# A change to a kernel

A Trainium2 kernel in raw Bass. Each change is traced through the code before it is run; then its result is given, and at the end why.

## The inputs

From the reference program:

~~~python
D_MODEL = 1024
BATCH = 1
SEQ = 1024
DEPTH = 2
BLOCK = 128
ROPE_THETA = 500000.0
ROPE_FRACTION = 4
EPS = 1e-6
CONV_CH = 512
CONV_K = 3
DIFF_HEADS = 4
DIFF_DK = 64
DIFF_DV = 128
SWA_Q_HEADS = 16
SWA_KV_HEADS = 4
SWA_HEAD_DIM = 64
SWA_WINDOW = 128
MEM_LEN = 256
XATTN_HEADS = 4
XATTN_HEAD_DIM = 128
N_GROUPS = 4
EXPERTS_PER_GROUP = 8
N_EXPERTS = N_GROUPS * EXPERTS_PER_GROUP
TOP_K = 2
EXPERT_HIDDEN = 512
A_IN = 3 * CONV_CH
DIFF_QK = DIFF_HEADS * 2 * DIFF_DK
B_IN = 2 * DIFF_QK + DIFF_HEADS * DIFF_DV
HYB_IN = A_IN + B_IN
HYB_OUT = CONV_CH + DIFF_HEADS * DIFF_DV
SWA_QW = SWA_Q_HEADS * SWA_HEAD_DIM
SWA_KVW = SWA_KV_HEADS * SWA_HEAD_DIM
SWA_IN = SWA_QW + 2 * SWA_KVW
XATTN_W = XATTN_HEADS * XATTN_HEAD_DIM
kernel_name = "hybrid_conv_diffattn_swa_sink_xmem_hmoe"
_drawn_inputs = setup_inputs
def setup_inputs(seed: int = 0) -> dict:
    key = jax.random.key(seed)
    ks = iter(jax.random.split(key, 32))
    n_even = (DEPTH + 1) // 2
    n_odd = DEPTH // 2
    f32 = jnp.float32
    def nrm(shape, scale):
        return jax.random.normal(next(ks), shape, f32) * scale
    def gain(shape):
        return 1.0 + 0.05 * jax.random.normal(next(ks), shape, f32)
    D = D_MODEL
    return {
        "x": nrm((BATCH, SEQ, D), 1.0),
        "mem": nrm((BATCH, MEM_LEN, D), 1.0),
        "mem_norm": gain((D,)),
        "mem_w_kv": nrm((D, 2 * XATTN_W), D ** -0.5),
        "norm_mix": gain((DEPTH, D)),
        "norm_xattn": gain((DEPTH, D)),
        "norm_ffn": gain((DEPTH, D)),
        "hyb_w_in": nrm((n_even, D, HYB_IN), D ** -0.5),
        "hyb_conv_w": nrm((n_even, CONV_K, CONV_CH), CONV_K ** -0.5),
        "diff_lambda": nrm((n_even, 4, DIFF_DK), 0.1),
        "diff_subln": gain((n_even, DIFF_DV)),
        "hyb_w_out": nrm((n_even, HYB_OUT, D), HYB_OUT ** -0.5),
        "swa_w_qkv": nrm((n_odd, D, SWA_IN), D ** -0.5),
        "swa_b_qkv": nrm((n_odd, SWA_IN), 0.02),
        "swa_sinks": nrm((n_odd, SWA_Q_HEADS), 0.5),
        "swa_w_out": nrm((n_odd, SWA_QW, D), SWA_QW ** -0.5),
        "swa_b_out": nrm((n_odd, D), 0.02),
        "xattn_w_q": nrm((DEPTH, D, XATTN_W), D ** -0.5),
        "xattn_w_o": nrm((DEPTH, XATTN_W, D), XATTN_W ** -0.5),
        "moe_w_group": nrm((DEPTH, D, N_GROUPS), D ** -0.5),
        "moe_b_group": nrm((DEPTH, N_GROUPS), 0.01),
        "moe_w_router": nrm((DEPTH, D, N_EXPERTS), D ** -0.5),
        "moe_b_router": nrm((DEPTH, N_EXPERTS), 0.01),
        "moe_w_gate_up": nrm((DEPTH, N_EXPERTS, D, 2 * EXPERT_HIDDEN), D ** -0.5),
        "moe_w_down": nrm((DEPTH, N_EXPERTS, EXPERT_HIDDEN, D), EXPERT_HIDDEN ** -0.5),
        "final_norm": gain((D,)),
    }
def setup_inputs(seed=0):
    import zlib
    import numpy as np
    out = dict(_drawn_inputs(seed))
    spreads = {}
    factors = {'norm_xattn': 3.13, 'swa_sinks': 5.827, 'moe_b_group': 3.819, 'moe_b_router': 3.401}
    for name, (base, spread) in spreads.items():
        noise = np.random.default_rng([zlib.crc32(name.encode()), seed]).standard_normal(out[name].shape)
        drawn = base * np.exp(spread * noise) if base else spread * noise
        out[name] = __import__('jax').numpy.asarray(drawn.astype(out[name].dtype))
    for name, factor in factors.items():
        out[name] = (out[name] * factor).astype(out[name].dtype)
    return out
~~~

## The kernel

This version passes the check below. Parts that the changes do not touch are left out, as marked.

~~~python
import math
from contextlib import ExitStack
import concourse.bass as bass
from concourse import mybir
P = 128
ALU = mybir.AluOpType
ACT = mybir.ActivationFunctionType
F32 = mybir.dt.float32
BF16 = mybir.dt.bfloat16
U32 = mybir.dt.uint32
I32 = mybir.dt.int32
AX = mybir.AxisListType.X
D = 1024
S = 1024
KD = D // P
# ... lines 16 to 21 left out
NG, EPG, NE = 4, 8, 32
# ... lines 23 to 45 left out
def build(nc, x, mem, mem_norm, mem_w_kv, norm_mix, norm_xattn, norm_ffn, hyb_w_in, hyb_conv_w,
# ... lines 47 to 50 left out
    with ctx:
        def sb(name, shape, dt=F32):
            return ctx.enter_context(nc.sbuf_tensor(name, shape, dt))
# ... lines 54 to 60 left out
        def loop_sem(name, credit):
            s = sem(name)
            credits.append((s, credit))
            return s
# ... lines 65 to 72 left out
        xs = sb("xs", [P, NB, D])
        hT = sb("hT", [P, KD, S])
        yT = sb("yT", [P, KD, S])
        W = sb("W", [P, 14336])
        prob = sb("prob", [P, 2048])
        probT = sb("probT", [P, 1024])
        qk = sb("qk", [P, 3, S])
# ... lines 80 to 121 left out
        pU = ctx.enter_context(nc.psum_tensor("pU", [P, 512], F32))
        h_dram = nc.dram_tensor("h_rows", [S, D], F32, kind="Internal").ap()
        y_dram = nc.dram_tensor("y_rows", [Y_ROWS, D], F32, kind="Internal").ap()
        slot = [W[:, 1024 * b:1024 * (b + 1)].rearrange("p (k n) -> p k n", k=KD) for b in range(6)]
# ... lines 126 to 416 left out
        def strassen_stream(name, gain, w_ready, rest, bias=None, preload=None, x_ready=None):
# ... lines 418 to 424 left out
            weight_sum = sem(name + "_weight_sum")
# ... lines 426 to 437 left out
            spare = val[:, :] if bias is None else rope[:, 0, :]
# ... lines 439 to 475 left out
            with nc.Block(no_gpsimd_drain=True) as block:
# ... lines 477 to 484 left out
                def _(pool):
                    def token_sums(t):
# ... lines 487 to 495 left out
                        nc.gpsimd.tensor_tensor(a(t, 0, 1), a(t, 0, 1), a(t, 1, 1), ALU.subtract).then_inc(token_sum, 1)
                        nc.gpsimd.tensor_tensor(a(t, 1, 0), a(t, 1, 0), a(t, 0, 0), ALU.subtract).then_inc(token_sum, 1)
# ... lines 498 to 519 left out
                def _(dve):
# ... lines 521 to 562 left out
                    for i in range(2):
                        nc.vector.tensor_tensor(s6[i], wb(0, 0)[:, 2 * i:2 * i + 2, :], wb(0, 1)[:, 2 * i:2 * i + 2, :],
                                                ALU.add).then_inc(weight_sum, 1)
                    dve.wait_ge(weight_sum, 2)
                    nc.vector.tensor_tensor(wb(0, 1), wb(0, 1), wb(1, 1), ALU.subtract).then_inc(weight_sum, 1)
                    for i in range(2):
                        nc.vector.tensor_tensor(s7[i], wb(1, 0)[:, 2 * i:2 * i + 2, :], wb(1, 1)[:, 2 * i:2 * i + 2, :],
                                                ALU.add).then_inc(weight_sum, 1)
                    dve.wait_ge(weight_sum, 5)
                    nc.vector.tensor_tensor(wb(1, 0), wb(1, 0), wb(0, 0), ALU.subtract).then_inc(weight_sum, 1)
                    nc.vector.tensor_tensor(s1[0], wb(0, 0), wb(1, 1), ALU.add).then_inc(weight_sum, 1)
# ... lines 574 to 602 left out
                def _(pe):
# ... lines 604 to 613 left out
                    def product(t, which):
# ... lines 615 to 617 left out
                        if t == 0 and which in W_SUMS:
                            pe.wait_ge(weight_sum, W_SUMS[which])
# ... lines 620 to 644 left out
        def memory_kv(pe, block):
# ... lines 646 to 654 left out
            elif XH <= c < XH + MB:
                m = c - XH
                for k in range(KD):
                    ins = nc.tensor.matmul((pO, pU)[m][:, :], memT[:, k, m * P:(m + 1) * P],
                                           w_out[:, k, 512:1024], start=(k == 0), stop=(k == KD - 1))
                ins.then_inc(mkv_done, 1)
        def keep_memory_kv(act):
            for h in range(XH):
                act.wait_ge(mkv_done, h + 1)
                nc.scalar.activation(memK[:, h, :], (A, B)[h // 2][:, 512 * (h % 2):512 * (h % 2) + MEM], ACT.Copy)
            for m in range(MB):
                act.wait_ge(mkv_done, XH + m + 1)
                nc.scalar.activation(memV[:, m, :], (pO, pU)[m][:, :], ACT.Copy)
        W_Q, W_K, W_V, W_C, W_U, W_B = range(6)
        hyb_col = (1536, 2048, 2560, CONV_CH, 2 * CONV_CH, 0)
        hyb_w_loaded = [sem(f"hyb_w{b}_loaded", keep=True) for b in range(6)]
        def load_first_hybrid(sp):
            for b in range(6):
                sp.dma_start(slot[b], hyb_w_in[0].rearrange("(k p) n -> p k n", p=P)[:, :, hyb_col[b]:hyb_col[b] + P]
                             ).then_inc(hyb_w_loaded[b], 16)
        def hybrid():
            w_in = hyb_w_in[0].rearrange("(k p) n -> p k n", p=P)
            w_loaded = hyb_w_loaded
            qk_product = loop_sem("hyb_qk_product", 7)
            v_product = loop_sem("hyb_v_product", 1)
            row_sum, weight_sum = sem("hyb_row_sum"), loop_sem("hyb_weight_sum", 4)
# ... lines 681 to 688 stand in the diff
            scored = loop_sem("hyb_scores", 16)
            maxed = loop_sem("hyb_max", 16)
            exped = loop_sem("hyb_exp", 16)
            ratio_step = loop_sem("hyb_ratio_step", 16)
            combined = loop_sem("hyb_combined", 8)
# ... lines 694 to 704 left out
            CH = 256
            conv = raw[:, :]
            gu = w_out[:, KD - 1, :]
# ... lines 708 to 711 left out
            raw_k = probT[:, :]
            h11, h12 = hT[:, 0:4, 0:512], hT[:, 0:4, 512:1024]
            h21, h22 = hT[:, 4:8, 0:512], hT[:, 4:8, 512:1024]
            T1, T2, T3, T4 = (xs[:, 2 * i:2 * i + 2, :].rearrange("p a (b n) -> p (a b) n", n=512) for i in range(4))
# ... lines 716 to 724 stand in the diff
                @block.sync
                def _(sp):
# ... lines 727 to 734 stand in the diff
                                sp.wait_ge(qk_product, j * 7 + 7)
                            sp.sem_inc(passed, 1)
                            sp.dma_start(slot[b], w_in[:, :, bass.ds(j * P + hyb_col[b], P)]
                                         ).then_inc(w_loaded[b], 16)
                    wo = hyb_w_out[0].rearrange("(k p) n -> p k n", p=P)
                    sp.dma_start(w_out[:, 0:KD - 1, :], wo[:, 0:KD - 1, :]).then_inc(s_wo[0], 16)
                    sp.wait_ge(qk_product, 7 * 5)
                    for c in range(NB):
                        sp.dma_start(xs[:, c, :], x[0, c * P:(c + 1) * P, :]).then_inc(s_x[c], 16)
                    sp.wait_ge(gated, 4 * 5)
                    sp.dma_start(w_out[:, KD - 1, :], wo[:, KD - 1, :]).then_inc(s_wo[0], 16)
                @block.tensor
                def _(pe):
                    def queries_and_keys(j):
                        def times(bank, w, h):
                            for k in range(4):
                                ins = nc.tensor.matmul(bank, w[:, k, :], h[:, k, :], start=(k == 0), stop=(k == 3))
                            ins.then_inc(qk_product, 1)
                        pe.wait_ge(w_loaded[W_Q], j * 16)
                        pe.wait_ge(w_loaded[W_K], j * 16)
                        times(A[:, 0:512], w11, h11)
                        pe.wait_ge(weight_sum, j * 4 + 1)
                        pe.wait_ge(row_sum, 1)
                        times(B[:, 0:512], S3, T3)
                        pe.wait_ge(weight_sum, j * 4 + 3)
                        pe.wait_ge(row_sum, 2)
                        times(A[:, 512:1024], S2, T2)
                        pe.wait_ge(row_sum, 3)
                        times(B[:, 512:1024], S1, T1)
                        pe.wait_ge(gated, j * 4)
                        times(pU[:, :], w12, h21)
                        pe.wait_ge(o_copied, j * 8)
                        pe.wait_ge(row_sum, 4)
                        times(pO[:, :], w22, T4)
                        pe.wait_ge(weight_sum, j * 4 + 4)
# ... lines 770 to 782 stand in the diff
                        pe.wait_ge(exped, j * 16 + 2 * n)
                        for f in range(0, w, 512):
                            f1 = min(w, f + 512)
                            for m in range(2):
                                half = slice(64 * m, 64 * m + 64)
                                nc.tensor.matmul((A, B)[m][:, f:f1], qk[half, 0, n * P:(n + 1) * P],
                                                 qk[half, 1, f:f1], start=True, stop=f1 != w)
# ... lines 790 to 821 left out
                    with pe.Fori(1, 5) as j:
# ... lines 823 to 827 left out
                        pe.wait_ge(w_loaded[W_V], j * 16)
                        for n in range(NB):
                            for k in range(KD):
                                ins = nc.tensor.matmul(A[:, n * P:(n + 1) * P], hT[:, k, n * P:(n + 1) * P],
                                                       slot[W_V][:, k, :], start=(k == 0), stop=(k == KD - 1))
                        ins.then_inc(v_product, 1)
                        for i in range(FIRST):
                            project_chunk(j, i)
                        pe.wait_ge(rope_step, j * 8 + 8)
# ... lines 837 to 839 left out
                        project_chunk(j, FIRST)
                        for n in range(NB):
                            turn(j, n)
                            if n + 1 < NB:
                                scores(j, n + 1)
                            weigh(j, n)
                            for i in range(BEHIND[n]):
                                project_chunk(j, chunk_at(n) + i)
                    turn_out(5)
# ... lines 849 to 860 stand in the diff
                            act.wait_ge(maxed, j * 16 + 2 * n + m + 1)
                            if m == 0:
                                act.wait_ge(turned0, j * 8 + n)
                                act.wait_ge(combined, j * 8 + n)
                                if n > 4:
# ... lines 866 to 869 left out
                    with act.Fori(1, 5) as j:
                        act.wait_ge(qk_product, j * 7 + 1)
                        act.wait_ge(gated, j * 4)
                        nc.scalar.activation(raw[:, 0:512], A[:, 0:512], ACT.Copy).then_inc(q_kept, 1)
                        for h in range(2):
                            act.wait_ge(o_turned, j * 2 + h + 1)
                            nc.scalar.activation(
                                yT[:, bass.ds(j + 2, 1), 512 * h:512 * h + 512].rearrange("p a n -> p (a n)"),
                                C[:, 512 * h:512 * h + 512], ACT.Copy, scale=subln[:, 0:1]).then_inc(o_stored, 1)
                        act.wait_ge(v_product, j + 1)
                        nc.scalar.activation(val[:, :], A, ACT.Copy).then_inc(v_copied, 1)
                        for i in range(FIRST):
# ... lines 882 to 885 left out
                        c_chunk(j, FIRST)
                        for n in range(NB):
# ... lines 888 to 890 left out
                            nc.scalar.activation(probT[:, 0:w0], C[:, 0:w0], ACT.Copy).then_inc(copied0, 1)
                            if n + 1 < NB:
                                exps(j, n + 1)
                            for i in range(BEHIND[n]):
                                c_chunk(j, chunk_at(n) + i)
                    for h in range(2):
                        act.wait_ge(o_turned, 5 * 2 + h + 1)
                        nc.scalar.activation(yT[:, 7, 512 * h:512 * h + 512], C[:, 512 * h:512 * h + 512],
                                             ACT.Copy, scale=subln[:, 0:1]).then_inc(o_stored, 1)
                @block.gpsimd
                def _(pool):
                    def weight_sums(j):
                        pool.wait_ge(w_loaded[W_Q], j * 16)
# ... lines 904 to 909 stand in the diff
                        pool.wait_ge(weight_sum, j * 4 + 3)
                        nc.gpsimd.tensor_tensor(S4, w12, S2, ALU.subtract).then_inc(weight_sum, 1)
# ... lines 912 to 933 stand in the diff
                            for t in (1, 2):
                                lo = max(c0, t)
                                dve.wait_ge(tapped, j * 12 + 3 * q + t)
                                nc.vector.scalar_tensor_tensor(conv[:, lo:c1], gu[:, lo - t:c1 - t],
# ... lines 938 to 949 stand in the diff
                            dve.wait_ge(exped, j * 16 + 2 * n + m - 1)
                            nc.vector.tensor_reduce(nmax[:, 0, m:m + 1], (A, B)[m][:, 0:(n + 1) * P], AX, ALU.max,
                                                    negate=True).then_inc(maxed, 1)
                    def combine(j, n):
                        w = (n + 1) * P
# ... lines 955 to 963 left out
                    nc.vector.tensor_tensor(T3, h22, h12, ALU.subtract).then_inc(row_sum, 1)
                    dve.wait_ge(row_sum, 1)
                    nc.vector.tensor_tensor(T2, T3, h11, ALU.add).then_inc(row_sum, 1)
                    nc.vector.tensor_tensor(T1, h12, h11, ALU.subtract).then_inc(row_sum, 1)
                    dve.wait_ge(row_sum, 3)
                    nc.vector.tensor_tensor(T4, T2, h21, ALU.subtract).then_inc(row_sum, 1)
                    def sum_products(j):
                        dve.wait_ge(qk_product, j * 7 + 3)
# ... lines 972 to 979 left out
                        dve.wait_ge(qk_product, j * 7 + 4)
# ... lines 981 to 984 left out
                        dve.wait_ge(qk_product, j * 7 + 5)
                        nc.vector.tensor_tensor(raw[:, 0:512], raw[:, 0:512], pU[:, :], ALU.add).then_inc(qk_sum, 1)
                        dve.wait_ge(qk_sum, j * 7 + 3)
                        dve.wait_ge(qk_product, j * 7 + 6)
                        nc.vector.tensor_tensor(raw_k[:, 0:512], raw_k[:, 0:512], pO[:, :],
                                                ALU.subtract).then_inc(qk_sum, 1)
                    def turn_pairs(j, t, src, dst, turned, scale):
                        at = j * 8 + 4 * t
                        dve.sem_inc(passed, 1)
                        nc.vector.stream_shuffle(turned, src, partner).then_inc(rope_step, 1)
                        dve.wait_ge(scored, j * 16)
                        nc.vector.scalar_tensor_tensor(dst, src, scale, rope[:, 0, :], ALU.mult,
                                                       ALU.mult).then_inc(rope_step, 1)
                        dve.wait_ge(rope_step, at + 1)
                        nc.vector.scalar_tensor_tensor(turned, turned, scale, rope[:, 1, :], ALU.mult,
                                                       ALU.mult).then_inc(rope_step, 1)
                        dve.wait_ge(rope_step, at + 3)
                        nc.vector.tensor_tensor(dst, dst, turned, ALU.add).then_inc(rope_step, 1)
                    dve.wait_ge(s_rope, 16)
# ... lines 1004 to 1009 stand in the diff
                                                ALU.add).then_inc(qk_sum, 1)
                        dve.wait_ge(qk_sum, j * 7 + 7)
                        dve.wait_ge(o_turned, j * 2 + 2)
                        turn_pairs(j, 1, raw[:, :], qk[:, 0, :], tmp[:, :], 0.125)
                        for i in range(FIRST):
                            ub_chunk(j, i)
                        dve.wait_ge(rope_step, j * 8 + 8)
                        maxima(j, 0)
                        combine(j, 0)
                        ub_chunk(j, FIRST)
                        for n in range(NB):
# ... lines 1021 to 1030 left out
                            if n + 1 < NB:
                                combine(j, n + 1)
                                for i in range(BEHIND[n]):
                                    ub_chunk(j, chunk_at(n) + i)
# ... lines 1035 to 1037 left out
                        for i in range(BEHIND[NB - 1] - 1):
                            ub_chunk(j, chunk_at(NB - 1) + i)
                        dve.wait_ge(sub_step, j * 4 + 1)
                        nc.vector.tensor_reduce(ssum[:, :], osq, AX, ALU.add).then_inc(sub_step, 1)
                        dve.wait_ge(sub_step, j * 4 + 2)
                        nc.vector.tensor_scalar(msq[:, :], ssum[:, :], 1.0 / P, EPS, ALU.mult,
                                                ALU.add).then_inc(sub_step, 1)
# ... lines 1045 to 1051 stand in the diff
        def win_slot(j, b):
            return own_place if (j, b) == (2, 3) else slot[b % 3]
        def load_window(sp, j, b):
            w_src = swa_w_qkv[0].rearrange("(k p) n -> p k n", p=P)
            if b in (K_, V_):
                c0 = (j - 1) * P + 1024 + 256 * (b - K_)
                sp.dma_start(win_slot(j, b), w_src[:, :, c0:c0 + P]).then_inc(win_w_loaded[b], 16)
            else:
                for h in range(2):
                    c0 = (j - 1) * 512 + 256 * (b // 2) + 64 * (b % 2) + 128 * h
                    sp.dma_start(win_slot(j, b)[:, :, 64 * h:64 * h + 64],
                                 w_src[:, :, c0:c0 + 64]).then_inc(win_w_loaded[b], 16)
# ... lines 1064 to 1066 left out
        def window_attention():
            NS = 2 * NB
            w_loaded = win_w_loaded
# ... lines 1070 to 1073 left out
            rope_step = loop_sem("win_rope_step", 20)
# ... lines 1075 to 1091 left out
            row_sum, weight_sum = sem("win_row_sum"), sem("win_weight_sum")
            h11, h12 = hT[:, 0:4, 0:512], hT[:, 0:4, 512:1024]
            h21, h22 = hT[:, 4:8, 0:512], hT[:, 4:8, 512:1024]
            T1, T2, T3, T4 = (W[:, 6144 + 2048 * i:8192 + 2048 * i].rearrange("p (k n) -> p k n", k=4) for i in range(4))
# ... lines 1096 to 1102 left out
            PAIR_BANKS = ((A[:, 0:512], A[:, 512:1024], B[:, 0:512], B[:, 512:1024], C[:, 0:512], C[:, 512:1024], pO[:, :]),
                          (pU[:, :], A[:, 0:512], A[:, 512:1024], B[:, 0:512], B[:, 512:1024], C[:, 0:512], C[:, 512:1024]))
            PAIR_RAW = ((raw[:, :], prob[:, 0:1024]), (probT[:, :], val[:, :]))
            flat = [W[:, 1024 * b:1024 * (b + 1)] for b in range(6)]
            Q = [qk[:, 0, :], qk[:, 1, :], qk[:, 2, :], flat[3]]
# ... lines 1108 to 1115 left out
            oT = [pO, pU]
# ... lines 1117 to 1119 left out
            def at(j, s):
                return j * NS + s + 1
            place = [(A[:, 0:512], A[:, 512:1024]), (B[:, 0:512], B[:, 512:1024]), (pO[:, :], pU[:, :]),
                     (A[:, 0:512], A[:, 512:1024]), (B[:, 0:512], B[:, 512:1024])]
            def project_block(pe, c):
                for b in range(3):
                    if c == 0:
                        pe.wait_ge(w_loaded[b], 32)
                    for k in range(KD):
                        ins = nc.tensor.matmul(place[b][c // 4][:, (c % 4) * P:(c % 4) * P + P], slot[b][:, k, :],
                                               hT[:, k, c * P:(c + 1) * P], start=(k == 0), stop=(k == KD - 1))
                    if c == NB - 1:
                        ins.then_inc(product[b], 1)
            def on_sync(sp):
                def double_keys(j):
                    sp.wait_ge(rope_step, j * 20 + 20)
# ... lines 1136 to 1149 left out
            def on_tensor(pe):
                def project(j, b):
                    pe.wait_ge(w_loaded[b], j * (16 if b == K_ else 32))
# ... lines 1153 to 1156 left out
                    for n in range(2):
                        for k in range(KD):
                            ins = nc.tensor.matmul(place[b][n], slot[b % 3][:, k, :], hT[:, k, 512 * n:512 * n + 512],
                                                   start=(k == 0), stop=(k == KD - 1))
                    ins.then_inc(product[b], 1)
                def scores(j, s):
# ... lines 1163 to 1165 left out
                    pe.wait_ge(exped, at(j, s - 2))
# ... lines 1167 to 1176 left out
                def turn(j, s):
                    pe.wait_ge(normed, at(j, s))
                    pe.wait_ge(copied, at(j, s - 1))
# ... lines 1180 to 1184 left out
                def weigh(j, s):
                    n, g, nb = s // 2, s % 2, width(s) // P
                    pe.wait_ge(copied, at(j, s))
                    pe.wait_ge(o_stored, at(j, s - 2))
# ... lines 1189 to 1195 left out
                def project_pair(u):
                    a11, a12, a21, a22 = quarters(u)
                    s1, s2, s3, s4 = weight_sums_of(u)
                    for i, (w, h) in enumerate(((a11, h11), (s3, T3), (s2, T2), (s1, T1), (a12, h21), (a22, T4), (s4, h22))):
                        if i == 0:
                            pe.wait_ge(w_loaded[2 * u], 64)
                            pe.wait_ge(w_loaded[2 * u + 1], 64)
                        if i in (1, 2, 3, 6):
                            pe.wait_ge(weight_sum, 4 * u + {1: 1, 2: 3, 3: 3, 6: 4}[i])
# ... lines 1205 to 1219 left out
                def project_second_half():
                    project_pair(0)
                    project_pair(1)
                    pe.wait_ge(w_loaded[K_], 2 * 16)
# ... lines 1224 to 1229 left out
                for j in (1, 2):
# ... lines 1231 to 1240 left out
                    pe.wait_ge(w_loaded[V_], j * 16)
# ... lines 1242 to 1247 left out
                    pe.wait_ge(rope_step, j * 20 + 20)
# ... lines 1249 to 1259 left out
            def on_scalar(act):
                def exps(j, s):
                    w, i = width(s), s % 2
                    act.wait_ge(maxed, at(j, s))
                    act.wait_ge(turned, at(j, s - 3))
                    act.wait_ge(inverted, at(j, s - 2))
# ... lines 1266 to 1269 left out
                    act.wait_ge(sunk, at(j, s))
                    nc.scalar.activation(sinkx[:, 2 + i, :], sinkx[:, i, :], ACT.Exp).then_inc(sunk_e, 1)
                def store(j, s):
                    act.wait_ge(weighed, at(j, s))
                    g, n = s % 2, s // 2
                    nc.scalar.activation(yT[:, bass.ds(4 * (j - 1) + 2 * g, 2), n * P:(n + 1) * P],
                                         oT[s % 2][:, 0:256].rearrange("p (b n) -> p b n", b=2),
                                         ACT.Copy).then_inc(o_stored, 1)
                for j in (1, 2):
                    act.wait_ge(turned, j * NS)
                    if j == 2:
                        for u in range(2):
                            act.wait_ge(pair_product, 7 * u + 1)
                            act.wait_ge(weighed, j * NS)
                            nc.scalar.activation(PAIR_RAW[u][0][:, 0:512], PAIR_BANKS[u][0], ACT.Copy).then_inc(pair_kept, 1)
                    for t in range(5) if j == 1 else (K_,):
                        act.wait_ge(product[t], j + 1)
                        act.wait_ge(rope_step, j * 20 + 4 * t - 2)
# ... lines 1288 to 1294 left out
                    act.wait_ge(rope_step, j * 20 + 20)
# ... lines 1296 to 1303 left out
            def on_gpsimd(pool):
                def weight_sums(u):
                    a11, a12, a21, a22 = quarters(u)
                    s1, s2, s3, s4 = weight_sums_of(u)
                    pool.wait_ge(w_loaded[2 * u], 64)
                    pool.wait_ge(w_loaded[2 * u + 1], 64)
                    nc.gpsimd.tensor_tensor(s3, a11, a21, ALU.subtract).then_inc(weight_sum, 1)
                    pool.wait_ge(weight_sum, 4 * u + 1)
                    nc.gpsimd.tensor_tensor(s1, a21, a22, ALU.add).then_inc(weight_sum, 1)
                    pool.wait_ge(weight_sum, 4 * u + 2)
                    nc.gpsimd.tensor_tensor(s2, s1, a11, ALU.subtract).then_inc(weight_sum, 1)
                    pool.wait_ge(weight_sum, 4 * u + 3)
                    nc.gpsimd.tensor_tensor(s4, a12, s2, ALU.subtract).then_inc(weight_sum, 1)
                pool.wait_ge(product[2], 2)
                nc.gpsimd.tensor_tensor(T3, h22, h12, ALU.subtract).then_inc(row_sum, 1)
                pool.wait_ge(row_sum, 1)
                nc.gpsimd.tensor_tensor(T2, T3, h11, ALU.add).then_inc(row_sum, 1)
                nc.gpsimd.tensor_tensor(T1, h12, h11, ALU.subtract).then_inc(row_sum, 1)
                pool.wait_ge(row_sum, 3)
                nc.gpsimd.tensor_tensor(T4, T2, h21, ALU.subtract).then_inc(row_sum, 1)
                weight_sums(0)
                for j in (1, 2):
                    if j == 2:
                        weight_sums(1)
                    for s in range(NS):
                        w, i = width(s), s % 2
                        pool.wait_ge(inverted, at(j, s))
# ... lines 1331 to 1333 left out
            def on_vector(dve):
                def maxima(j, s):
                    w, i, g = width(s), s % 2, s % 2
                    dve.wait_ge(scored, at(j, s))
                    dve.wait_ge(exped, at(j, s - 2))
                    nc.vector.tensor_reduce(nmax[:, i, :], SC[i][:, :, 0:w], AX, ALU.max,
                                            negate=True).then_inc(max_step, 1)
                    dve.wait_ge(max_step, at(j, s))
# ... lines 1342 to 1344 left out
                    dve.wait_ge(maxed, at(j, s))
                    dve.wait_ge(sunk_e, at(j, s - 2))
# ... lines 1347 to 1349 left out
                def reciprocals(j, s):
                    i = s % 2
                    dve.wait_ge(exped, at(j, s))
                    dve.wait_ge(sunk_e, at(j, s))
                    nc.vector.tensor_tensor(psum_[:, i, :], psum_[:, i, :], sinkx[:, 2 + i, :],
                                            ALU.add).then_inc(summed, 1)
                    dve.wait_ge(summed, at(j, s))
                    dve.wait_ge(normed, at(j, s - 2))
                    nc.vector.reciprocal(rsum[:, i, :], psum_[:, i, :]).then_inc(inverted, 1)
                def rotate(j, n, t, src):
# ... lines 1360 to 1362 left out
                    dve.wait_ge(rope_step, first)
                    dve.sem_inc(passed, 1)
                    nc.vector.stream_shuffle(tmp[:, :], src, partner).then_inc(rope_step, 1)
# ... lines 1366 to 1369 left out
                    ins.then_inc(rope_step, 1)
                    dve.wait_ge(rope_step, first + 1)
                    nc.vector.scalar_tensor_tensor(tmp[:, :], tmp[:, :], scale, rope[:, 1, :], ALU.mult,
                                                   ALU.mult).then_inc(rope_step, 1)
                    dve.wait_ge(rope_step, first + 3)
                    for dst, lo, hi in parts:
                        ins = nc.vector.tensor_tensor(dst[lo:hi, :], dst[lo:hi, :], tmp[lo:hi, :], ALU.add)
                    ins.then_inc(rope_step, 1)
                def sum_pair(u, last):
# ... lines 1379 to 1405 left out
                    nc.vector.scalar_tensor_tensor(qb[:, 0:512], qb[:, 0:512], bb, p4, ALU.add,
                                                   ALU.subtract).then_inc(pair_sum, 1)
                    dve.wait_ge(pair_sum, 7 * u + 6)
                for j in (1, 2):
# ... lines 1410 to 1413 left out
                    else:
# ... lines 1415 to 1421 left out
                        dve.wait_ge(rope_step, j * 20 + 20)
# ... lines 1423 to 1433 left out
                    for s in range(NS):
# ... lines 1435 to 1439 left out
                        dve.wait_ge(turned, at(j, s))
# ... lines 1441 to 1452 left out
        def cross_attention(l):
            name, NS = f"cross{l}", 2 * XH
            chunk = sem(name + "_q_chunk")
# ... lines 1456 to 1629 left out
        class Routing:
# ... lines 1631 to 1683 left out
            def logits(self, pe, i):
                c0, c1 = self.parts[i]
# ... lines 1686 to 1695 left out
            def turn_logits(self, pe, i):
                c0, c1 = self.parts[i]
# ... lines 1698 to 1745 left out
            def keep_logits(self, act, i):
                c0, c1 = self.parts[i]
# ... lines 1748 to 1757 left out
            def rooms(self):
                flat, at = [qk[:, 0:2, :].rearrange("p a n -> p (a n)")], [0]
# ... lines 1760 to 1794 left out
            def choose_group(self, dve, i):
                c0, c1 = self.parts[i]
# ... lines 1797 to 1814 left out
            def choose_experts(self, dve, i):
                c0, c1 = self.parts[i]
# ... lines 1817 to 1827 left out
            def vector(self, dve):
# ... lines 1829 to 1838 left out
                spare, full, lfrom, pick, hop = room(NE), room(NE), room(NE), room(NE), room(NE)
# ... lines 1840 to 2298 left out
def kernel(**inputs):
# ... lines 2300 to 2307 left out
    for name, a in given:
        arrays[f"in_{name}_dram"] = a
        args.append(nc.dram_tensor(f"in_{name}_dram", a.shape, mybir.dt.from_np(a.dtype),
                                   kind="ExternalInput").ap())
# ... lines 2312 to 2315 left out
~~~

## The check

Each version is built for the chip and then run in the instruction-level simulator with its race detector on. The run must end, and the outputs must be finite and agree with the reference within bounds. A version can fail by a data race, a semaphore race, a deadlock, NaN or inf, wrong values, a read of memory that it has not written, or a refusal by the build. The simulator fills memory that was never written with NaN and refuses most reads of bytes that still belong to an earlier tile.

## Change 1, to the kernel above

~~~diff
--- before.py
+++ after.py
@@ -681,8 +681,9 @@
             q_kept, qk_sum = loop_sem("hyb_first_kept", 1), loop_sem("hyb_qk_sum", 7)
             rope_step = loop_sem("hyb_rope_step", 8)
             v_copied = loop_sem("hyb_v_copied", 1)
-            chunk = loop_sem("hyb_conv_chunk", 12)
-            c_copied = loop_sem("hyb_c_copied", 4)
+            chunk = loop_sem("hyb_conv_chunk", 11)
+            c_copied = loop_sem("hyb_c_copied", 2)
+            chunk_sum, gate_sum = loop_sem("hyb_chunk_sum", 14), loop_sem("hyb_gate_weight_sum", 4)
             cu_done = loop_sem("hyb_cu_done", 4)
             tapped = loop_sem("hyb_conv_tap", 12)
             gated = loop_sem("hyb_gated", 4)
@@ -716,9 +717,15 @@
             w11, w12 = slot[W_Q][:, 0:4, :], slot[W_Q][:, 4:8, :]
             w21, w22 = slot[W_K][:, 0:4, :], slot[W_K][:, 4:8, :]
             spare = yT[:, 6:8, :].rearrange("p a n -> p (a n)")
-            S1, S2, S3, S4 = (spare[:, 512 * i:512 * i + 512].rearrange("p (k n) -> p k n", n=P) for i in range(4))
-            FIRST, BEHIND = 2, (1, 1, 1, 1, 1, 1, 1, 2)
-            assert FIRST + 1 + sum(BEHIND) == 12
+            S2, S3, S4, G3 = (spare[:, 512 * i:512 * i + 512].rearrange("p (k n) -> p k n", n=P) for i in range(4))
+            S1 = w21
+            c11, c12 = slot[W_C][:, 0:4, :], slot[W_C][:, 4:8, :]
+            c21, c22 = slot[W_U][:, 0:4, :], slot[W_U][:, 4:8, :]
+            G2, G4 = (qk[:, 2, 512 * i:512 * i + 512].rearrange("p (k n) -> p k n", n=P) for i in range(2))
+            G1 = c21
+            FIRST, BEHIND = 2, (1, 1, 1, 1, 1, 1, 1, 1)
+            assert FIRST + 1 + sum(BEHIND) == 11
+            READ = (1, 4, 6, 7, 10, 12, 14)
             def chunk_at(n):
                 return FIRST + 1 + sum(BEHIND[:n])
             with nc.Block(no_gpsimd_drain=True) as block:
@@ -727,8 +734,10 @@
                     give_credits(sp)
                     with sp.Fori(1, 4) as j:
                         for b in range(6):
-                            if b in (W_C, W_U, W_B):
-                                sp.wait_ge({W_C: c_copied, W_U: cu_done, W_B: gated}[b], j * 4 + 4)
+                            if b == W_B:
+                                sp.wait_ge(gated, j * 4 + 4)
+                            elif b in (W_C, W_U):
+                                sp.wait_ge(chunk, j * 11 + 7)
                             elif b == W_V:
                                 sp.wait_ge(v_product, j + 1)
                             else:
@@ -770,13 +779,40 @@
                         pe.wait_ge(qk_sum, j * 7 + 2)
                         times(B[:, 0:512], S4, h22)
                     def project_chunk(j, i):
-                        q, kind = i // 3, i % 3
-                        b = (W_C, W_U, W_B)[kind]
-                        pe.wait_ge(w_loaded[b], j * 16)
-                        pe.wait_ge((gated, c_copied, cu_done)[kind], j * 4 + q + (1 if kind else 0))
-                        for k in range(KD):
-                            ins = nc.tensor.matmul(pU[:, 0:CH], slot[b][:, k, :], hT[:, k, q * CH:(q + 1) * CH],
-                                                   start=(k == 0), stop=(k == KD - 1))
+                        def times(at, w, h):
+                            for k in range(4):
+                                ins = nc.tensor.matmul(pU[:, at:at + CH], w[:, k, :], h[:, k, :],
+                                                       start=(k == 0), stop=(k == 3))
+                            return ins
+                        if i in (0, 8, 9, 10):
+                            pe.wait_ge(gated, j * 4 + max(i - 7, 0))
+                        else:
+                            pe.wait_ge(chunk_sum, j * 14 + READ[i - 1])
+                        if i < 6:
+                            c0 = CH * (i // 3)
+                            here = slice(c0, c0 + CH)
+                            if i % 3 == 0:
+                                pe.wait_ge(w_loaded[W_C], j * 16)
+                                pe.wait_ge(w_loaded[W_U], j * 16)
+                                times(0, c11, h11[:, :, here])
+                                pe.wait_ge(gate_sum, j * 4 + 3)
+                                ins = times(CH, G2, T2[:, :, here])
+                            elif i % 3 == 1:
+                                times(0, G3, T3[:, :, here])
+                                ins = times(CH, G1, T1[:, :, here])
+                            else:
+                                times(0, c12, h21[:, :, here])
+                                ins = times(CH, c22, T4[:, :, here])
+                        elif i == 6:
+                            pe.wait_ge(gate_sum, j * 4 + 4)
+                            for c in range(2):
+                                ins = times(CH * c, G4, h22[:, :, CH * c:CH * c + CH])
+                        else:
+                            q = i - 7
+                            pe.wait_ge(w_loaded[W_B], j * 16)
+                            for k in range(KD):
+                                ins = nc.tensor.matmul(pU[:, 0:CH], slot[W_B][:, k, :], hT[:, k, q * CH:(q + 1) * CH],
+                                                       start=(k == 0), stop=(k == KD - 1))
                         ins.then_inc(chunk, 1)
                     def scores(j, n):
                         w = (n + 1) * P
@@ -849,12 +885,11 @@
                 @block.scalar
                 def _(act):
                     def c_chunk(j, i):
-                        if i % 3 == 0:
-                            q = i // 3
-                            act.wait_ge(chunk, j * 12 + i + 1)
+                        if i in (0, 3):
+                            c0 = CH * (i // 3)
+                            act.wait_ge(chunk, j * 11 + i + 1)
                             act.wait_ge(rope_step, j * 8 + 6)
-                            nc.scalar.activation(conv[:, q * CH:(q + 1) * CH], pU[:, 0:CH],
-                                                 ACT.Copy).then_inc(c_copied, 1)
+                            nc.scalar.activation(conv[:, c0:c0 + CH], pU[:, 0:CH], ACT.Copy).then_inc(c_copied, 1)
                     def exps(j, n):
                         w = (n + 1) * P
                         for m in range(2):
@@ -904,6 +939,7 @@
                         pool.wait_ge(w_loaded[W_K], j * 16)
                         pool.wait_ge(qk_product, j * 7)
                         nc.gpsimd.tensor_tensor(S3, w11, w21, ALU.subtract).then_inc(weight_sum, 1)
+                        pool.wait_ge(weight_sum, j * 4 + 1)
                         nc.gpsimd.tensor_tensor(S1, w21, w22, ALU.add).then_inc(weight_sum, 1)
                         pool.wait_ge(weight_sum, j * 4 + 2)
                         nc.gpsimd.tensor_tensor(S2, S1, w11, ALU.subtract).then_inc(weight_sum, 1)
@@ -912,22 +948,61 @@
                     def inverse_root(j):
                         pool.wait_ge(sub_step, j * 4 + 3)
                         nc.gpsimd.tensor_tensor(rstd[:, :], msq[:, :], mhalf[:, :], ALU.pow).then_inc(sub_rstd, 1)
+                    def gate_sums(j):
+                        pool.wait_ge(w_loaded[W_C], j * 16)
+                        pool.wait_ge(w_loaded[W_U], j * 16)
+                        pool.wait_ge(chunk, j * 11)
+                        nc.gpsimd.tensor_tensor(G3, c11, c21, ALU.subtract).then_inc(gate_sum, 1)
+                        pool.wait_ge(gate_sum, j * 4 + 1)
+                        nc.gpsimd.tensor_tensor(G1, c21, c22, ALU.add).then_inc(gate_sum, 1)
+                        pool.wait_ge(rope_step, j * 8 + 4)
+                        pool.wait_ge(gate_sum, j * 4 + 2)
+                        nc.gpsimd.tensor_tensor(G2, G1, c11, ALU.subtract).then_inc(gate_sum, 1)
+                        pool.wait_ge(gate_sum, j * 4 + 3)
+                        nc.gpsimd.tensor_tensor(G4, c12, G2, ALU.subtract).then_inc(gate_sum, 1)
                     weight_sums(1)
                     with pool.Fori(1, 4) as j:
+                        gate_sums(j)
                         weight_sums(j + 1)
                         inverse_root(j)
+                    gate_sums(4)
                     inverse_root(4)
                 @block.vector
                 def _(dve):
                     def ub_chunk(j, i):
-                        q, kind = i // 3, i % 3
-                        c0, c1 = q * CH, (q + 1) * CH
-                        if kind == 1:
-                            dve.wait_ge(chunk, j * 12 + i + 1)
-                            dve.wait_ge(c_copied, j * 4 + q + 1)
-                            dve.wait_ge(gated, j * 4 + q)
-                            nc.vector.tensor_tensor(gu[:, c0:c1], conv[:, c0:c1], pU[:, 0:CH],
-                                                    ALU.mult).then_inc(cu_done, 1)
+                        dve.wait_ge(chunk, j * 11 + i + 1)
+                        at, low, high = j * 14, pU[:, 0:CH], pU[:, CH:2 * CH]
+                        if i < 6:
+                            c = i // 3
+                            a0, b0 = slice(CH * c, CH * c + CH), slice(512 + CH * c, 512 + CH * c + CH)
+                            n = at + 6 * c
+                            if i % 3 == 0:
+                                dve.wait_ge(c_copied, j * 2 + c + 1)
+                                if c == 0:
+                                    dve.wait_ge(gated, j * 4)
+                                nc.vector.tensor_tensor(conv[:, b0], conv[:, a0], high, ALU.add).then_inc(chunk_sum, 1)
+                            elif i % 3 == 1:
+                                dve.wait_ge(chunk_sum, n + 1)
+                                nc.vector.tensor_tensor(gu[:, a0], conv[:, b0], low, ALU.add).then_inc(chunk_sum, 1)
+                                dve.wait_ge(chunk_sum, n + 2)
+                                nc.vector.tensor_tensor(gu[:, b0], gu[:, a0], high, ALU.add).then_inc(chunk_sum, 1)
+                                nc.vector.tensor_tensor(conv[:, b0], conv[:, b0], high, ALU.add).then_inc(chunk_sum, 1)
+                            else:
+                                dve.wait_ge(chunk_sum, n + 4)
+                                nc.vector.tensor_tensor(conv[:, a0], conv[:, a0], low, ALU.add).then_inc(chunk_sum, 1)
+                                nc.vector.tensor_tensor(gu[:, a0], gu[:, a0], high, ALU.subtract).then_inc(chunk_sum, 1)
+                        elif i == 6:
+                            dve.wait_ge(chunk_sum, at + 12)
+                            for c in range(2):
+                                b0 = slice(512 + CH * c, 512 + CH * c + CH)
+                                nc.vector.tensor_tensor(conv[:, b0], conv[:, b0], pU[:, CH * c:CH * c + CH],
+                                                        ALU.add).then_inc(chunk_sum, 1)
+                        else:
+                            q = i - 7
+                            c0, c1 = q * CH, (q + 1) * CH
+                            if q == 0:
+                                dve.wait_ge(chunk_sum, at + 14)
+                            nc.vector.tensor_tensor(gu[:, c0:c1], conv[:, c0:c1], gu[:, c0:c1], ALU.mult).then_inc(cu_done, 1)
                             dve.wait_ge(cu_done, j * 4 + q + 1)
                             nc.vector.tensor_scalar(conv[:, c0:c1], gu[:, c0:c1], conv_w[:, 2, bass.ds(j - 1, 1)],
                                                     None, ALU.mult).then_inc(tapped, 1)
@@ -938,12 +1013,10 @@
                                                                conv_w[:, 2 - t, bass.ds(j - 1, 1)],
                                                                conv[:, lo:c1], ALU.mult, ALU.add
                                                                ).then_inc(tapped, 1)
-                        if kind == 2:
-                            dve.wait_ge(chunk, j * 12 + i + 1)
                             dve.wait_ge(tapped, j * 12 + 3 * q + 3)
                             nc.vector.tensor_tensor(
                                 yT[:, bass.ds(j - 1, 1), c0:c1].rearrange("p a n -> p (a n)"),
-                                conv[:, c0:c1], pU[:, 0:CH], ALU.mult).then_inc(gated, 1)
+                                conv[:, c0:c1], low, ALU.mult).then_inc(gated, 1)
                     def maxima(j, n):
                         for m in range(2):
                             dve.wait_ge(scored, j * 16 + 2 * n + m + 1)
@@ -1004,6 +1077,7 @@
                     with dve.Fori(1, 5) as j:
                         sum_products(j)
                         dve.wait_ge(qk_sum, j * 7 + 6)
+                        dve.wait_ge(chunk, j * 11)
                         turn_pairs(j, 0, raw_k, qk[:, 1, :], qk[:, 2, :], 1.0)
                         dve.wait_ge(qk_product, j * 7 + 7)
                         nc.vector.tensor_tensor(raw[:, 512:1024], raw[:, 512:1024], B[:, 0:512],
@@ -1045,7 +1119,7 @@
                         dve.wait_ge(sub_rstd, j + 1)
                         nc.vector.tensor_tensor(ofull, ofull, rstd[:, :].unsqueeze(2).broadcast_to([P, NB, P]),
                                                 ALU.mult).then_inc(sub_step, 1)
-                        ub_chunk(j, 11)
+                        ub_chunk(j, 10)
         NBLK, K_, V_ = 6, 4, 5
         win_w_loaded = [sem(f"win_w{b}_loaded", keep=True) for b in range(NBLK)]
         own_place = yflat[:, 6144:7168].rearrange("p (k n) -> p k n", k=KD)
~~~

### Trace

1. The diff in order.
   - Semaphores: `chunk` credit 12→11, `c_copied` 4→2; new `chunk_sum` (14) and `gate_sum` (4).
   - Operands: `S2, S3, S4, G3` in `yT[:, 6:8]`; `S1 = w21`, `G1 = c21` in place; `G2, G4` in `qk[:, 2, :]`; 11 chunks, `READ` table.
   - Sync: slots `W_C`, `W_U` reload on `chunk`.
   - Tensor: `project_chunk` makes seven products per half from slots C and U, `hT` quarters and `T1..T4`, in bank pU.
   - Scalar: `c_chunk` copies only chunks 0 and 3.
   - GpSimd: an extra `weight_sum` wait and `gate_sums`.
   - Vector: `ub_chunk` combines products in `conv` and `gu`; a `chunk` wait before `turn_pairs(j, 0)`; the tail call is now `ub_chunk(j, 10)`.

2. Algebra. With a11=c11, a12=c12, a21=c21, a22=c22, the sums are G3=a11-a21, G1=a21+a22, G2=G1-a11, G4=a12-G2. On the row side T3=h22-h12, T2=T3+h11, T1=h12-h11, T4=T2-h21.
   - Chunk 0: `conv[a0]` = a11·h11 and `conv[b0]` = that + G2·T2.
   - Chunk 1: `gu[a0]` = conv[b0] + G3·T3, `gu[b0]` = gu[a0] + G1·T1, `conv[b0]` += G1·T1.
   - Chunk 2: `conv[a0]` += a12·h21 and `gu[a0]` -= a22·T4.
   - Chunk 6: `conv[b0]` += G4·h22.
   
   These are the four quarters of the Winograd form: C in `conv`, U in `gu`. Values agree.

3. Counts. `chunk_sum` per trip: 1, 3, 2, 1, 3, 2, 2 = 14. Running totals after chunks 0..6 are 1, 4, 6, 7, 10, 12, 14, equal to `READ`. For j=1, chunk 1 waits for 14+1=15, which comes after the Vector read of the high half. The Scalar read of the low half is covered too, because that Vector add first waits `c_copied` 2+0+1=3. Chunks 3+8=11 match `FIRST + 1 + sum(BEHIND)` = 2+1+8. Chunks 8..10 wait `gated` j*4+1..3, and chunk 7 waits `chunk_sum` j*14+14. Every reuse of pU is covered.

4. pU holds two groups, columns 0:256 and 256:512. Could the second `start` damage the first? The Trainium skill's PSUM page says the start flag clears written-bits over the bank but leaves data. The first group has finished its four matmuls, and nothing adds to it later. The readers wait for `chunk`, raised by the last matmul; matmuls complete in program order. The data survives.

5. In-place sums on GpSimd. `S1` overwrites w21, which S3 reads; the added `pool.wait_ge(weight_sum, j * 4 + 1)` orders it. `G1` overwrites c21 after `gate_sum` j*4+1. `G2` waits j*4+2 and `G4` waits j*4+3. Tensor chunk 0 waits j*4+3, by which time G3, G1 and G2 exist; chunk 6 waits j*4+4. All operands are SBUF fp32, legal for this engine.

6. Is `qk[:, 2, :]` free for G2 and G4? Vector uses it as `turned` in `turn_pairs(j, 0)`, whose four increments end at `rope_step` j*8+4; `gate_sums` waits for precisely that value before G2. In the other direction the new `dve.wait_ge(chunk, j * 11)` holds the next shuffle until the preceding trip's chunks have all been multiplied, so that Tensor has read G2 and G4: 22 for j=2, and 11 credit + 11 chunks gives 22. Closed both ways.

7. `yT` overlap. At j=4 Scalar stores into `yT[:, 6]`, where S2 and S3 lie. The store waits `o_turned`; the order of that turn after the products is in the left-out lines 823 to 827. The same two planes held S1 and S2 before. G3 sits in plane 7, written only after the loop behind `turn_out(5)`, later on Tensor than all chunks. No fault is shown by the printed lines.

8. Slot reload. For j=1 sync waits `chunk` 11+7=18, reached after the product with G4, so all reads of slots C and U by Tensor have ended. The Tensor reads themselves depended on GpSimd's sums: chunk 6 waited `gate_sum` 8, so GpSimd has finished too. The last trip, j=3, waits for 40 and loads the weights for j=4. Covered.

9. Deadlock. `gate_sums(1)` waits `rope_step` 12 before `weight_sums(2)`. The shuffle behind `rope_step` 12 needs the products of j=1 and the credited `chunk` 11, not any chunk of trip 1. `weight_sums(2)` needs products 14, already issued in trip 1. `inverse_root(1)` comes after that and serves Vector late in the trip. No cycle appears in the printed waits.

10. `T1..T4` now have a new reader: `project_chunk` uses `T2[:, :, here]`, `T3`, `T1`, `T4`. Where do they live? `T1, T2, T3, T4 = (xs[:, 2 * i:2 * i + 2, :]...)`, so T1 = xs planes 0-1, T2 = 2-3, T3 = 4-5, T4 = 6-7. Who overwrites xs? The sync block, unchanged: `sp.wait_ge(qk_product, 7 * 5)` followed by `sp.dma_start(xs[:, c, :], x[0, c * P:(c + 1) * P, :])` for c in 0..7. Is 35 late enough? Credit is 7 and each j adds 7, so 35 is reached with the seventh query/key product of j=4. Previously that was the last read of the T sums; now chunks 0..5 of j=4 read them afterwards.

11. Does any other sync wait cover this? Just before it, sync passes its j=3 waits: `chunk` 3*11+7=40 and `gated` 16. Both are met by trip 3. Trip 4's chunks carry `chunk` from 44 to 55. The `w_out[:, 0:KD - 1, :]` load has no wait on them. The `gated` 20 wait stands after all eight x loads. On the Tensor side, `project_chunk(4, i)` waits `gated`, `chunk_sum`, `gate_sum`, `w_loaded`, none tied to `s_x`. Thus the loads into xs[:, 2:4] and the matmul with `T2` are unordered. Chunks 3 to 5 of j=4 come even later, interleaved with the scores, and would likely multiply raw x rows in place of the sums.

12. Weighing. Steps 2 to 6, 8 and 9 close; step 7 rests partly on lines left out. Steps 10 and 11 give a missing order on every schedule: the x loads against the T reads of the fourth trip. Wrong values in the gated channels of that trip would follow, but the race detector meets the unordered access first. The forecast is a data race on xs.

Verdict before the run: it fails with a data race (chance of passing: 3 in 100).

### Result

The version failed with a data race.

~~~text
RaceCondition: Single-core race (core 0)
READ(xs) without proper synchronization with prior op WRITE(xs) that updates x_loaded2 to 32, but this READ only waited on x_loaded2 >= 16. The prior op is SDMA packets on HWDGE queue of SP (qSPDynamicHW) engines 0,1,2,3,4,5,6,7,8,9,10,11,12,13,14,15 (#46 on engine 0).
Prior Instruction I-622 :  SP DMACopy out=[dt.float32@xs_set+2048:[[8192, 128], [1, 1024]]] in=[dt.float32@in_x_dram_set+262144:[[1024, 128], [1, 1024]]] queue=qSPDynamicHW mode=Copy oob_is_err=True cce_op=AluOpType.bypass single_packet=False ant_dge_precooked=True  update:S[x_loaded2]+=16
Current Instruction I-785 :  PE Matmult wait:S[hyb_gate_weight_sum]>=R[PE_tmp_656] out=[dt.float32@pU_set+256:[[512, 128], [1, 256]]] in=[dt.float32@xs_set+2048:[[8192, 128], [1, 256]], dt.float32@qk_set+2048:[[3072, 128], [1, 128]]] start_tensor_calc=True stop_tensor_calc=False tile_size=(128, 128) tile_position=(0, 0) 
~~~

## Trying a fix

Steps 10 and 11 found this fault. I-622 is the load of `xs[:, 2, :]`, raising `x_loaded2` to 32; I-785 is chunk 0's `T2` matmul, covered only for 16. The load must also wait for `chunk` 4*11+6=50, the last `T` read.

~~~diff
--- before.py
+++ after.py
@@ -749,4 +749,5 @@
                     sp.dma_start(w_out[:, 0:KD - 1, :], wo[:, 0:KD - 1, :]).then_inc(s_wo[0], 16)
                     sp.wait_ge(qk_product, 7 * 5)
+                    sp.wait_ge(chunk, 11 * 4 + 6)
                     for c in range(NB):
                         sp.dma_start(xs[:, c, :], x[0, c * P:(c + 1) * P, :]).then_inc(s_x[c], 16)
~~~

Chunk 5 of trip 4 raises `chunk` to 50 with its `T4` product; chunk 6 and later read no `T`, and matmuls complete in order. All eight x loads follow every reader. No printed line of this block waits for those loads, so a deadlock is unlikely. The remaining risk is a fault later in trip 4, likely where `yT` stores meet `S2`, `S3` and `G3`, or wrong values that the race hid. Chance of passing: 84 in 100.

The patched version passed the check.

The run bears out the cause: the x loads now start only once `chunk` has reached 50 of its final 55. It is a cure, but was not run on a chip. The loads can no longer overlap chunks 0 to 5 of the fourth trip. One wait serves all planes, but only planes 6 and 7, which hold `T4`, need 50. The load I-622 overwrites part of `T2`, which is last read in chunk 3, so a wait for 48 would do for that load. The retained `qk_product` wait is now redundant.

## Why change 1 failed

The deciding rule is that a load which overwrites a buffer must be ordered after the last read of the bytes that it overwrites. Before the change that was the sixth product of j=4, `times(pO[:, :], w22, T4)`, which precedes the seventh on Tensor, so the old wait protected all four sums. The Trainium skill's overview says engines synchronise only through semaphores, so a chip can multiply raw x rows in place of sums.

The trace in hindsight. The trace's forecast was right; steps 10 and 11 decided it. Step 10, "Previously that was the last read of the T sums": the seventh product is `times(B[:, 0:512], S4, h22)`; the last T read was the sixth. Step 7, "The same two planes held S1 and S2 before": planes 6 and 7 held all of S1 to S4, with S1 and S2 in plane 6. Step 7 also rested on left-out lines. Step 3, "Every reuse of pU is covered": no printed wait orders chunk 0's first matmul after Vector's read of the fifth product in pU, so that order likely rests on left-out lines. The patched version passes with the in-place sums, the `qk` scratch and the `yT` places unchanged, so those doubts are settled for the simulator only.

To carry over. When a change gives an existing scratch buffer a new, later reader, find every later write to the same bytes, by a DMA or by an engine, and recount whether its waits, directly or through other waits, cover the new last read.
